# A change to a kernel

A Trainium2 kernel in raw Bass. Each change is traced through the code before it is run; then its result is given, and at the end why.

## The inputs

From the reference program:

~~~python
D_MODEL = 1024
BATCH = 1
SEQ = 256
DEPTH = 2
N_META = 16
D_MIX = D_MODEL
POOL_WIDTH = D_MIX // 4
POOL_WINDOWS = (2, 4, 8, 16)
POOL_GROUP = POOL_WIDTH // len(POOL_WINDOWS)
CONV_WIDTH = D_MIX // 4
CONV_K = 3
GLA_WIDTH = D_MIX // 2
GLA_HEADS = 4
GLA_DV = GLA_WIDTH // GLA_HEADS
GLA_DK = GLA_DV // 2
GLA_KW = GLA_HEADS * GLA_DK
GLA_GATE_RANK = 16
GLA_TAU = 16.0
GLA_CHUNK = 64
D_FF = 2816
FFN_RESID = 0.5
EPS = 1e-6
PROJ_SIZES = (POOL_WIDTH, CONV_WIDTH, CONV_WIDTH, CONV_WIDTH, GLA_KW, GLA_KW, GLA_WIDTH, GLA_GATE_RANK, GLA_WIDTH)
D_PROJ = sum(PROJ_SIZES)
kernel_name = 'hymba_pool_conv_gla_macaron_block'
_drawn_inputs = setup_inputs
def setup_inputs(seed: int = 0) -> dict:
    key = jax.random.key(seed)
    ks = jax.random.split(key, 22)
    f32 = jnp.float32
    nrm = lambda k, shape, s: jax.random.normal(k, shape, f32) * s
    gain = lambda k, shape: 1.0 + 0.02 * jax.random.normal(k, shape, f32)
    return {
        'x': nrm(ks[0], (BATCH, SEQ, D_MODEL), 1.0),
        'meta': nrm(ks[1], (N_META, D_MODEL), 1.0),
        'ffn1_pre': gain(ks[2], (DEPTH, D_MODEL)),
        'ffn1_post': gain(ks[3], (DEPTH, D_MODEL)),
        'ffn1_wg': nrm(ks[4], (DEPTH, D_MODEL, D_FF), D_MODEL ** -0.5),
        'ffn1_wu': nrm(ks[5], (DEPTH, D_MODEL, D_FF), D_MODEL ** -0.5),
        'ffn1_wd': nrm(ks[6], (DEPTH, D_FF, D_MODEL), D_FF ** -0.5),
        'mix_pre': gain(ks[7], (DEPTH, D_MODEL)),
        'mix_post': gain(ks[8], (DEPTH, D_MODEL)),
        'w_in': nrm(ks[9], (DEPTH, D_MODEL, D_PROJ), D_MODEL ** -0.5),
        'pool_w': nrm(ks[10], (DEPTH, len(POOL_WINDOWS), POOL_GROUP, POOL_GROUP), POOL_GROUP ** -0.5),
        'pool_scale': gain(ks[11], (DEPTH, POOL_WIDTH)),
        'conv_w': nrm(ks[12], (DEPTH, CONV_K, CONV_WIDTH), CONV_K ** -0.5),
        'gla_w2': nrm(ks[13], (DEPTH, GLA_GATE_RANK, GLA_KW), GLA_GATE_RANK ** -0.5),
        'gla_b2': nrm(ks[14], (DEPTH, GLA_KW), 0.01),
        'gla_norm': gain(ks[15], (DEPTH, GLA_WIDTH)),
        'w_out': nrm(ks[16], (DEPTH, D_MIX, D_MODEL), D_MIX ** -0.5),
        'ffn2_pre': gain(ks[17], (DEPTH, D_MODEL)),
        'ffn2_post': gain(ks[18], (DEPTH, D_MODEL)),
        'ffn2_wg': nrm(ks[19], (DEPTH, D_MODEL, D_FF), D_MODEL ** -0.5),
        'ffn2_wu': nrm(ks[20], (DEPTH, D_MODEL, D_FF), D_MODEL ** -0.5),
        'ffn2_wd': nrm(ks[21], (DEPTH, D_FF, D_MODEL), D_FF ** -0.5),
    }
def setup_inputs(seed=0):
    import zlib
    import numpy as np
    out = dict(_drawn_inputs(seed))
    spreads = {}
    factors = {'ffn1_post': 3.232,
     'mix_post': 2.691,
     'pool_scale': 12.181,
     'gla_b2': 8.0,
     'gla_norm': 13.593,
     'ffn2_pre': 4.072,
     'ffn2_post': 16.417}
    for name, (base, spread) in spreads.items():
        noise = np.random.default_rng([zlib.crc32(name.encode()), seed]).standard_normal(out[name].shape)
        drawn = base * np.exp(spread * noise) if base else spread * noise
        out[name] = __import__('jax').numpy.asarray(drawn.astype(out[name].dtype))
    for name, factor in factors.items():
        out[name] = (out[name] * factor).astype(out[name].dtype)
    return out
~~~

## The kernel

This version passes the check below. Parts that the changes do not touch are left out, as marked.

~~~python
from contextlib import ExitStack
import numpy as np
import concourse.bass as bass
from concourse import mybir
ALU = mybir.AluOpType
ACT = mybir.ActivationFunctionType
F32 = mybir.dt.float32
F32R = mybir.dt.float32r
I32 = mybir.dt.int32
U32 = mybir.dt.uint32
P = 128
NMETA = 16
# ... lines 13 to 17 left out
HEADS = 4
# ... lines 19 to 38 left out
def shape_constants(T):
# ... lines 40 to 42 left out
    for g, w in enumerate(POOL_WINDOWS):
        at = P + (g // 2) * T
        c[(g % 2) * 64:(g % 2) * 64 + 64, at:at + T] = 1.0 / np.minimum(t + 1, w)
    s, t = np.arange(P)[:, None] % 32, np.arange(32)[None, :]
    at = P + 2 * T
# ... lines 48 to 52 left out
def trunk(nc, x, meta, ffn1_pre, ffn1_post, ffn1_wg, ffn1_wu, ffn1_wd, mix_pre, mix_post, w_in,
# ... lines 54 to 56 left out
    T = SEQ + NMETA
    DEPTH = w_in.shape[0]
# ... lines 59 to 62 left out
    for layer in range(DEPTH):
        for kind in ("ffn1", "mix", "ffn2"):
            last = layer == DEPTH - 1
            phases.append(dict(
                kind=kind, layer=layer, u0=u0, b=len(phases),
# ... lines 68 to 72 left out
    NB = len(phases)
    def weights(ph):
        wg, wu, wd = (ffn1_wg, ffn1_wu, ffn1_wd) if ph["kind"] == "ffn1" else (ffn2_wg, ffn2_wu, ffn2_wd)
# ... lines 76 to 78 left out
    with ctx:
        def sb(name, shape, dt=F32):
            return ctx.enter_context(nc.sbuf_tensor(name, shape, dt))
        def sem(name):
            return ctx.enter_context(nc.semaphore(name))
# ... lines 84 to 94 left out
        w_glow = sb("w_glow", [P, DEPTH * KT, NMETA])
        ones = sb("ones", [P, T])
        par = sb("par", [P, P])
        r_pre = sb("r_pre", [P, T])
        eps = sb("eps", [P, 1])
        tables = sb("tables", [P, 32])
        w2 = sb("w2", [NMETA, DEPTH, 256])
# ... lines 102 to 107 stand in the diff
        stats = mean4[:, 0:24].rearrange("p (t n) -> p t n", t=2)
        moments, last_ms, last_rms, last_inv = (mean4[:, 24 + 4 * i:28 + 4 * i].rearrange("p (t n) -> p t n", t=2)
                                                for i in range(4))
        def mask(n, rows, cols):
            at = P + 2 * T + n * 32
            return cst[0:rows, at:at + cols].bitcast(U32)
        ffn_floats = 2 * FT * T + 8 * T
        PAD = 16
        mix_floats = (6 * 2 + 4 * 4 + 2 * HEADS + 4 + 2 + 8) * T + 1536 + 8 * 32 + 4 * TAIL + 2 * (2 + T) + 2 * T // BASE
# ... lines 117 to 139 left out
        la = place("la", [P, 2, T])
# ... lines 141 to 143 left out
        kd = place("kd", [P, 2, 2, T])
        v_tok = place("v_tok", [P, 3, 512])
        s_all = place("s_all", [P, 2, HEADS, T])
# ... lines 147 to 156 left out
        r_sq = g_out[:, 3, :]
        v_end = v_tok[:, 2, P:2 * P]
        inv_dec = lt
# ... lines 160 to 165 stand in the diff
                                 for i in range(3))
        ps = ctx.enter_context(nc.psum_tensor("ps", [P, 8, 512], F32))
        raw_in = [sem(f"raw_in{i}") for i in range(RING)]
# ... lines 169 to 190 left out
        xh_ready = sem("xh_ready")
        xl_ready = sem("xl_ready")
        sq_ready = sem("sq_ready")
# ... lines 194 to 200 stand in the diff
        post_bc = sem("post_bc")
        eps_set = sem("eps_set")
        dve = sem("dve")
# ... lines 204 to 209 left out
        pair_out = sem("pair_out")
        sq_pair = sem("sq_pair")
        sq_used = sem("sq_used")
        sq_acc = sem("sq_acc")
        sq_step = sem("sq_step")
        sq_half = sem("sq_half")
        sq_sum = sem("sq_sum")
        ss_post = sem("ss_post")
        done_out = sem("done_out")
        last_gain_in = sem("last_gain_in")
        tok_mm = sem("tok_mm")
        tok_ms = sem("tok_ms")
# ... lines 222 to 249 left out
        o_inv = sem("o_inv")
        og_done = sem("og_done")
        o_bc = sem("o_bc")
# ... lines 253 to 255 left out
        glow_out = sem("glow_out")
# ... lines 257 to 274 left out
        def load_rows(eng, name, src, per, landed):
# ... lines 276 to 280 left out
            eng.dma_start(par_rows[r0:r0 + DEPTH * per, :], by_tile).then_inc(landed, 16)
        def f32(ap):
            return ap.bitcast(F32)
        def quarters(x_, t0):
            return x_[:, t0:T].rearrange("p (j t) -> p j t", j=4)
# ... lines 286 to 289 left out
        def spread(ph_t0, n):
            w = (T - ph_t0) // 4
            src = ps[:, 4:8, 0:w]
            return src if n == 1 else src.unsqueeze(1).to_broadcast([P, n, 4, w])
# ... lines 294 to 398 left out
        def _(act):
# ... lines 400 to 409 left out
            def high(slot, n, arrived, free):
                act.wait_ge(raw_in[slot], arrived)
                act.wait_ge(unit_used, free)
                act.activation(w_hi[:, slot, 0:n], raw[:, slot, 0:n], ACT.Copy).then_inc(unit_hi, 1)
# ... lines 414 to 421 left out
            def pair_evac(blk, pair, bank, t0, sem_, count):
                src = ps[:, bank:bank + 2, 0:T - t0]
                mix = phases[blk]["kind"] == "mix"
                if pair < 3:
# ... lines 426 to 428 left out
                    act.activation(f[:, 2 * pair:2 * pair + 2, t0:T], src, ACT.Copy).then_inc(pair_out, 1)
# ... lines 430 to 437 left out
            def high_x(kk):
                act.wait_ge(h_ready, kk + 1)
                act.activation(x_hi[:, kk, :], h[:, kk, :], ACT.Copy, scale=col("ffn1_pre", 0, kk)).then_inc(xh_ready, 1)
            def first_high():
                tiles = lambda w: w[:, 0].rearrange("p (s n) -> p s n", s=2)[:, :, 512:1024]
                act.wait_ge(raw_in[0], 32)
                act.activation(tiles(w_hi), tiles(raw), ACT.Copy).then_inc(unit_hi, 1)
            def first_part(s_, arrived):
                act.wait_ge(arrived, 16)
                act.activation(w_hi[:, 0, 1024 * s_:1024 * s_ + 512], raw[:, 0, 1024 * s_:1024 * s_ + 512], ACT.Copy)\
# ... lines 448 to 464 left out
            for ph in phases:
                u0, layer, bnd, t0 = ph["u0"], ph["layer"], ph["b"], ph["t_in"]
                if bnd:
                    split_h(bnd, {"ffn1": "ffn1_pre", "mix": "mix_pre", "ffn2": "ffn2_pre"}[ph["kind"]], layer, t0)
                w4 = (T - t0) // 4
# ... lines 470 to 479 stand in the diff
                    fi = ph["f"]
                    def group(parity, ua, i4, i32, idx, dst, first=False):
                        high(ua % RING, UNIT, i32 + 32 * (ua // RING + 1), i4 + (ua + 1))
# ... lines 483 to 489 left out
                        act.activation(dst, up[:, parity, :, t0:T], ACT.Copy).then_inc(hid_hi_ready, 1)
# ... lines 491 to 496 left out
                    if bnd == NB - 1:
# ... lines 498 to 516 left out
                else:
                    m, t1 = ph["m"], ph["t_out"]
# ... lines 519 to 528 left out
                    def scores_out(j):
                        act.wait_ge(job_mm, JOBS * m + j + 1)
                        bank = job_bank(j)
                        if j < JOBS - 2:
                            bs = 2 * BASE << (j - 1)
                            hf = bs // 2
                            for o in range(0, P, bs):
                                src = ps[o:o + hf, bank:bank + 2, 0:4 * hf].rearrange("p r (g t) -> p r g t", g=4)
                                dst = s_all[o:o + hf, :, :, o + hf:o + bs].rearrange("p c (a r) t -> p r (c a) t", r=2)
                                last = act.activation(dst, src, ACT.Copy)
                        elif j == JOBS - 2:
                            last = act.activation(
                                s_all[:, 0, :, P:2 * P].rearrange("p (a r) t -> p r a t", r=2),
                                ps[:, bank:bank + 2, 0:2 * P].rearrange("p r (a t) -> p r a t", a=2), ACT.Copy)
                        else:
                            for c, at in ((0, 2 * P), (1, P)):
                                src = ps[:, bank:bank + 2, 2 * TAIL * c:2 * TAIL * (c + 1)]
                                last = act.activation(
# ... lines 547 to 553 stand in the diff
                    act.activation(lt[:, :, :], la[:, :, :], ACT.Abs).then_inc(lt_step, 1)
                    act.wait_ge(lt_step, 3 * m + 1)
                    act.activation(lt[:, :, :], lt[:, :, :], ACT.Exp, scale=-1.0).then_inc(lt_step, 1)
# ... lines 557 to 561 left out
                    act.activation(v[:, 0:2, :], ps[:, 6:8, 0:T], ACT.Copy)
                    act.activation(v_end[:, 0:64].rearrange("p (h t) -> p h t", h=2), ps[:, 6:8, T - 32:T],
                                   ACT.Copy).then_inc(v_out, 1)
# ... lines 565 to 568 left out
                    act.activation(v[:, 2:4, :], ps[:, 0:2, 0:T], ACT.Copy)
                    act.activation(v_end[:, 64:128].rearrange("p (h t) -> p h t", h=2), ps[:, 0:2, T - 32:T],
                                   ACT.Copy).then_inc(v_out, 1)
# ... lines 572 to 574 left out
                    for ch in range(2):
                        act.activation(v_tok[:, ch, :], ps[:, ch, :], ACT.Copy)
                    act.activation(v_tok[:, 2, 0:P], ps[:, 6, 0:P], ACT.Copy).then_inc(vt_out, 1)
# ... lines 578 to 586 left out
                    for o in range(0, P, 32):
                        last = act.activation(s_all[o:o + 32, :, :, o:o + 32].rearrange("p c (a r) t -> p r (c a) t", r=2),
                                              s_c[o:o + 32], ACT.Copy)
# ... lines 590 to 593 left out
                    def high_y(dst, src, **kw):
                        act.activation(dst, src, ACT.Copy, **kw).then_inc(y_hi, 1)
                    act.wait_ge(pool_mm, m + 1)
                    for a in range(2):
                        high_y(yq_hi[:, a, t1:T], ps[:, 2 + a, t1:T], scale=col("pool_scale", layer, a))
# ... lines 599 to 602 left out
                    for a in range(2):
                        act.wait_ge(y_ready, 6 * m + a + 1)
                        high_y(yq_hi[:, 2 + a, t1:T], c_cu[:, a, t1:T])
                    for p_ in range(2):
                        act.wait_ge(o_mm, 2 * m + p_ + 1)
                        act.activation(o_sq2[:, p_, :, t1:T], ps[:, 4 + 2 * p_:6 + 2 * p_, t1:T], ACT.Square)\
                           .then_inc(o_sq, 1)
                    act.wait_ge(o_sum, m + 1)
                    act.activation(la[:, 0, t1:T], ps[:, 3, t1:T], ACT.Sqrt, bias=eps[:, :], scale=1.0 / P)\
                       .then_inc(o_root, 1)
                    load_table(ACT.Silu)
                    for n in range(2):
                        act.wait_ge(m_evac, EVACS * m + OUT[("g0", "g1")[n]])
# ... lines 616 to 622 stand in the diff
                    ahead(13)
                    ahead(14)
                    load_table(ACT.Sqrt)
                    ahead(15)
                    for pair in range(2):
                        pair_evac(bnd, pair, 2 * pair, t1, unit_used, last_of(ph, 11))
                    ahead(16)
                    pair_evac(bnd, 2, 4, t1, half_done, m + 1)
                    pair_evac(bnd, 3, 6, t1, unit_used, last_of(ph, 13))
                t_end = ph["t_out"] if ph["kind"] == "mix" else t0
                act.wait_ge(ss_post, bnd + 1)
                w4 = (T - t_end) // 4
                act.activation(mean4[:, 0:w4], ps[:, 3, 0:w4], ACT.Sqrt, bias=eps[:, :],
                               scale=1.0 / D).then_inc(post_root, 1)
        @block.vector
        def _(v_):
# ... lines 639 to 649 left out
            def tok(r, a, t0):
                return r[:, t0:T].unsqueeze(1).to_broadcast([P, a, T - t0])
            def new_h(bnd, post, pre, layer, layer_pre, t0):
                def low_x(kk):
                    v_.wait_ge(xh_ready, 8 * bnd + kk + 1)
                    v_.scalar_tensor_tensor(x_lo[:, kk, t0:T], h[:, kk, t0:T], col(pre, layer_pre, kk),
                                            f32(x_hi[:, kk, t0:T]), ALU.mult, ALU.subtract).then_inc(xl_ready, 1)
# ... lines 657 to 662 left out
                def add(kk):
                    v_.wait_ge(dve, c[kk])
                    v_.scalar_tensor_tensor(h[:, kk, t0:T], f[:, kk, t0:T], col(post, layer, kk),
                                            h[:, kk, t0:T], ALU.mult, ALU.add).then_inc(h_ready, 1)
# ... lines 667 to 676 left out
                if phases[bnd]["kind"] == "mix":
                    v_.wait_ge(pre_inv, bnd + 1)
                    v_.wait_ge(glow_mm, phases[bnd]["m"] + 1)
                    w4 = T // 4
# ... lines 681 to 684 left out
                    last.then_inc(glow_out, 1)
                for kk in range(6, KT):
                    low_x(kk)
            def invert(root, count, done, t0):
                w4 = (T - t0) // 4
                v_.wait_ge(root, count)
                v_.reciprocal(root4[:, 0:w4], mean4[:, 0:w4]).then_inc(done, 1)
            def last_rows(u0):
# ... lines 693 to 708 left out
                for tt in range(2):
# ... lines 710 to 714 left out
                    v_.scalar_tensor_tensor(last_ms[:, tt, 0:1], moments[:, tt, 0:1], moments[:, tt, 0:1],
                                            moments[:, tt, 1:2], ALU.mult, ALU.add).then_inc(tok_ms, 1)
# ... lines 717 to 736 left out
            v_.memset(ones[:, :], 1.0).then_inc(ones_set, 1)
# ... lines 738 to 755 left out
            def low_x(kk):
                v_.wait_ge(xh_ready, kk + 1)
                v_.scalar_tensor_tensor(x_lo[:, kk, :], h[:, kk, :], col("ffn1_pre", 0, kk),
                                        f32(x_hi[:, kk, :]), ALU.mult, ALU.subtract).then_inc(xl_ready, 1)
# ... lines 760 to 777 left out
            invert(pre_root, 1, pre_inv, 0)
            POST = {"ffn1": "ffn1_post", "mix": "mix_post", "ffn2": "ffn2_post"}
            PRE = {"ffn1": "ffn1_pre", "mix": "mix_pre", "ffn2": "ffn2_pre"}
            for ph in phases:
                u0, layer, bnd, t0 = ph["u0"], ph["layer"], ph["b"], ph["t_in"]
                low_unit(u0 + 3, UNIT)
                if ph["kind"] != "mix":
                    fi = ph["f"]
# ... lines 786 to 792 stand in the diff
                        v_.tensor_tensor(gate[:, parity, :, t0:T], ps[:, bank:bank + 2, 0:T - t0],
                                         tok(r_pre, 2, t0), ALU.mult).then_inc(gate_ready, 1)
                        v_.tensor_tensor(up[:, parity, :, t0:T], ps[:, bank + 2:bank + 4, 0:T - t0],
                                         tok(r_pre, 2, t0), ALU.mult).then_inc(up_evac, 1)
# ... lines 797 to 802 left out
                    if bnd == NB - 1:
                        last_rows(u0)
                        continue
                    for pair in range(KT // 2):
                        last_pair = pair == KT // 2 - 1
                        for j in range(4):
# ... lines 809 to 811 left out
                            elif j < 3 and bnd < NB - 1:
                                low_unit(u, UNIT)
                        if bnd == 0 and pair == 1:
                            other_parameters()
                            v_.wait_ge(glow_in, 16 * DEPTH)
                            c0 = C["mix_pre"][0]
                            v_.tensor_tensor(w_glow[:, :, :], w_glow[:, :, :],
                                             par[:, c0:c0 + DEPTH * KT].unsqueeze(2).to_broadcast([P, DEPTH * KT, NMETA]),
                                             ALU.mult).then_inc(glow_ready, 1)
                    t_end = t0
                else:
                    m, t_end = ph["m"], ph["t_out"]
                    t1, tz = t_end, proj_from(ph, "cc")
# ... lines 825 to 862 left out
                    def k_decay(j):
# ... lines 864 to 868 left out
                        v_.tensor_tensor(keys(kd[:, j % 2]), keys(k), keys(d), ALU.mult).then_inc(k_dec, 1)
                    def take_scores(j):
# ... lines 871 to 875 left out
                        last = v_.copy_predicated(
                            s_c[:, :, :, :], mask(j, P, 32).unsqueeze(1).unsqueeze(1).to_broadcast([P, 2, 4, 32]), src)
                        if j < TAILED:
                            last = v_.copy_predicated(
                                s_last[:, :, :], mask(j, P, 32)[:, TAIL:32].unsqueeze(1).to_broadcast([P, 2, TAIL]),
                                ps[:, bank:bank + 2, P:P + TAIL])
                        last.then_inc(cp_out, 1)
                    def low_y(n, kk, src):
                        v_.wait_ge(y_hi, 8 * m + n)
                        hi, lo = (yq_hi, yq_lo) if kk < 4 else (x_hi, x_lo)
                        v_.tensor_tensor(lo[:, kk, t1:T], src, f32(hi[:, kk, t1:T]), ALU.subtract).then_inc(y_lo, 1)
                    def out_of_psum(name, dst, bank, used, by=r_pre):
                        ta = proj_from(ph, name)
                        v_.wait_ge(unit_used, last_of(ph, used))
                        v_.tensor_tensor(dst[:, :, ta:T], ps[:, bank:bank + 2, ta:T], tok(by, 2, ta), ALU.mult)\
                          .then_inc(m_evac, 1)
                    v_.wait_ge(z_mm, m + 1)
                    for a in range(2):
                        last = v_.tensor_scalar(la[:, a, :], ps[:, 4 + a, 0:T], col("gla_b2", layer, a),
# ... lines 895 to 900 stand in the diff
                    out_of_psum("k", k[:, :, :], 2, 1, by=r_sq)
                    v_.wait_ge(lt_step, 3 * m + 3)
                    flat = lambda x_: x_[:, :, :].rearrange("p a t -> p (a t)")
                    c = mark(v_.scalar_tensor_tensor(flat(la), flat(la), 0.0, flat(lt), ALU.min, ALU.subtract))
                    v_.wait_ge(dve, c)
                    for a in range(2):
                        c = mark(v_.tensor_tensor_scan(b[:, a, :], ones[:, 0:T], la[:, a, :], 0.0, ALU.mult, ALU.add))
# ... lines 908 to 939 left out
                    for a in range(2):
                        v_.wait_ge(y_hi, 8 * m + a + 1)
                        v_.scalar_tensor_tensor(yq_lo[:, a, t1:T], ps[:, 2 + a, t1:T], col("pool_scale", layer, a),
                                                f32(yq_hi[:, a, t1:T]), ALU.mult, ALU.subtract).then_inc(y_lo, 1)
                    v_.wait_ge(m_evac, EVACS * m + OUT["cc"])
                    v_.wait_ge(unit_used, last_of(ph, 7))
                    v_.tensor_tensor(z_pad[:, :, 2 + tz:2 + T], ps[:, 0:2, tz:T], c_cu[:, :, tz:T], ALU.mult).then_inc(m_evac, 1)
                    v_.wait_ge(m_evac, EVACS * m + OUT["cu"])
                    for a in range(2):
                        c = mark(v_.tensor_scalar(c_cu[:, a, t1:T], z_pad[:, a, 2 + t1:2 + T], col("conv_w", layer, 4 + a),
                                                  None, ALU.mult))
                    for j in (1, 0):
                        for a in range(2):
                            v_.wait_ge(dve, c - 1)
                            c = mark(v_.scalar_tensor_tensor(c_cu[:, a, t1:T], z_pad[:, a, j + t1:j + T],
                                                             col("conv_w", layer, 2 * j + a), c_cu[:, a, t1:T],
                                                             ALU.mult, ALU.add))
                    for a in range(2):
                        v_.wait_ge(dve, c - 1 + a)
                        v_.tensor_tensor(c_cu[:, a, t1:T], c_cu[:, a, t1:T], c_b[:, a, t1:T], ALU.mult).then_inc(y_ready, 1)
                    ahead(10)
                    for a in range(2):
                        low_y(a + 3, 2 + a, c_cu[:, a, t1:T])
# ... lines 963 to 965 left out
                    v_.reciprocal(la[:, 1, t1:T], la[:, 0, t1:T]).then_inc(o_inv, 1)
                    def gated(a):
                        v_.wait_ge(g_silu, 2 * m + a // 2 + 1)
                        return v_.scalar_tensor_tensor(y_head[:, a, t1:T], ps[:, 4 + a, t1:T], col("gla_norm", layer, a),
                                                       g_out[:, a, t1:T], ALU.mult, ALU.mult)
                    gated(0)
                    gated(1)
                    out_of_psum("g1", g_out[:, 2:4, :], 0, 9)
# ... lines 974 to 982 stand in the diff
                    low_y(8, 7, y_head[:, 3, t1:T])
                    for j in range(12, 17):
                        ahead(j)
# ... lines 986 to 991 left out
                new_h(bnd + 1, POST[ph["kind"]], PRE[nx["kind"]], layer, nx["layer"], t_end)
        @block.gpsimd
        def _(pool):
# ... lines 995 to 1020 left out
            for ph in phases:
# ... lines 1022 to 1024 left out
                if ph["kind"] != "mix":
                    fi = ph["f"]
                    def group(parity, idx, dst_hi, dst_lo):
                        pool.wait_ge(silu_done, idx)
                        pool.wait_ge(up_evac, idx + 2)
                        pool.tensor_tensor(up[:, parity, :, t0:T], gate[:, parity, :, t0:T],
                                           up[:, parity, :, t0:T], ALU.mult).then_inc(hid_mul, 1)
# ... lines 1032 to 1101 left out
        def _(pe):
# ... lines 1103 to 1106 left out
            def unit(slot, count, view, k_list, m_list, bank, xs, t0, k_first, k_last, high=None, low=None,
                     m_sets=None, after=None, before_last=None, at=-1, between=None):
                pe.wait_ge(unit_lo, count)
                xh, xl = xs
                m_sets = m_sets or [m_list]
                def low_part(kk, kg, ms_):
                    pe.wait_ge(*low(kg))
# ... lines 1114 to 1117 left out
                for n, ms_ in enumerate(m_sets):
                    for kk, kg in enumerate(k_list):
# ... lines 1120 to 1122 left out
                        if high:
                            pe.wait_ge(*high(kg))
# ... lines 1125 to 1149 left out
            def add_tile(bank, src, t0, first, last):
                w4 = (T - t0) // 4
                for j in range(4):
                    ins = pe.matmul(ps[32 * j:32 * j + 32, bank, 0:w4], ones[:, 0:32],
                                    src[:, t0 + j * w4:t0 + (j + 1) * w4], start=first, stop=last)
                return ins
            def spread_roots(t0, done):
                w4 = (T - t0) // 4
                for j in range(4):
                    ins = pe.matmul(ps[:, 4 + j, 0:w4], ones[32 * j:32 * j + 1, 0:P], root4[32 * j:32 * j + 1, 0:w4],
                                    start=True, stop=True)
                ins.then_inc(done, 1)
            def sum_pairs(blk, t0):
                pe.wait_ge(sq_acc, blk + 1)
                if phases[blk]["kind"] == "mix":
                    pe.wait_ge(pair_out, 4 * blk + 2)
                add_tile(3, squares(blk, 0)[:, 0], t0, True, False)
                if phases[blk]["kind"] == "mix":
# ... lines 1168 to 1173 left out
                if n == 1:
                    last.then_inc(ss_post, 1)
            def opening(ph, view_of, t0):
# ... lines 1177 to 1189 stand in the diff
                                         stop=True)
                    last.then_inc(z_mm, 1)
                def with_low(j):
# ... lines 1193 to 1200 stand in the diff
                        for mm in range(4):
                            ta = first_token(mm)
                            last = pe.matmul(ps[:, mm, ta - t0:T - t0], view(w_hi, kk, mm), x_lo[:, kg, ta:T],
                                             start=False, stop=kg == KT - 1)
                    last.then_inc(unit_used, 1)
                def first_units():
                    def products(w, j, k_list):
                        view = view_of(j)
                        for kk in k_list:
                            kg = 4 * j + kk
                            pe.wait_ge(xh_ready, kg + 1)
                            for mm in range(4):
                                pe.matmul(ps[:, mm, 0:T], view(w, kk, mm), x_hi[:, kg, :],
                                          start=kg == 0 and w is w_hi, stop=False)
# ... lines 1215 to 1232 left out
                for j in range(2 if bnd else 0):
# ... lines 1234 to 1236 left out
                    for kk in range(4):
                        kg = 4 * j + kk
                        pe.wait_ge(xh_ready, 8 * bnd + kg + 1)
                        for mm in range(4):
                            ta = first_token(mm)
                            o = ps[:, mm, ta - t0:T - t0]
                            pe.matmul(o, view(w_hi, kk, mm), x_hi[:, kg, ta:T], start=kg == 0, stop=False)
                            pe.matmul(o, view(w_lo, kk, mm), x_hi[:, kg, ta:T], start=False, stop=False)
# ... lines 1245 to 1253 left out
                if ph["kind"] == "mix":
                    pe.wait_ge(glow_ready, 1)
                    w4 = T // 4
                    for kk in range(KT):
                        for j in range(4):
                            last = pe.matmul(ps[32 * j:32 * j + NMETA, 5, 0:w4], w_glow[:, ph["layer"] * KT + kk, :],
                                             h[:, kk, j * w4:(j + 1) * w4], start=kk == 0, stop=kk == KT - 1)
# ... lines 1261 to 1268 stand in the diff
            def last_down(d0, hid_tile, ups):
                def products(half, j, tt):
# ... lines 1271 to 1276 left out
                    for kk in range(nk):
                        kg = k0 + kk
                        if half == 0 and tt == 0:
                            pe.wait_ge(*hid_tile(kg))
                        pe.matmul(o, hid_hi[:, kg, rows_], w(w_hi, kk), start=kg == 0, stop=False)
                        pe.matmul(o, hid_lo[:, kg, rows_], w(w_hi, kk), start=False, stop=False)
                        last = pe.matmul(o, hid_hi[:, kg, rows_], w(w_lo, kk), start=False, stop=kg == FT - 1)
# ... lines 1284 to 1330 left out
            for ph in phases:
                u0, layer, bnd, t0 = ph["u0"], ph["layer"], ph["b"], ph["t_in"]
                xs = (x_hi, x_lo)
                if ph["kind"] != "mix":
                    fi = ph["f"]
                    def group(parity, ja, i4, idx):
                        pe.wait_ge(up_evac, idx)
                        for j in range(2):
                            u = u0 + ja + j
                            unit(u % RING, i4 + (u + 1 + RING), up_view(u % RING), range(4 * j, 4 * j + 4), range(4),
# ... lines 1341 to 1347 stand in the diff
                    d0 = u0 + UP_UNITS
                    hid = (hid_hi, hid_lo)
                    pe.wait_ge(up_evac, GROUPS * fi + GROUPS + 1)
                    def hid_tile(kg):
                        return (hid_lo_ready, GROUPS * fi + kg // 2 + 1 + 2)
                    if bnd == NB - 1:
                        last_down(d0, hid_tile, GROUPS * fi + GROUPS + 2)
                        continue
                    for pair in range(KT // 2):
# ... lines 1357 to 1363 left out
                        for j, nk in enumerate(DOWN_K):
# ... lines 1365 to 1368 left out
                            if pair == 3 and j == 3:
                                kw = dict(m_sets=[[0], [1]], after=[tile_done])
# ... lines 1371 to 1377 left out
                else:
                    m, t1 = ph["m"], ph["t_out"]
# ... lines 1380 to 1393 left out
                    def wait_out(name):
                        pe.wait_ge(m_evac, EVACS * m + OUT[name])
# ... lines 1396 to 1465 left out
                    for a in range(2):
                        last = pe.matmul(ps[:, 2 + a, t1:T], wp[:, layer, a, :], y_tmp[:, a, t1:T], start=True, stop=True)
# ... lines 1468 to 1474 left out
                    for hh in range(HEADS):
                        vv = v_tok[:, :, hh * P:(hh + 1) * P]
                        o = ps[:, 4 + hh]
                        pe.matmul(o[:, t1:T], vv[:, 0], s_all[:, 0, hh, t1:T], start=True, stop=False)
                        pe.matmul(o[:, P:T], vv[:, 1], s_all[:, 1, hh, 0:P + TAIL], start=False, stop=False)
                        rows_ = slice(32 * hh, 32 * hh + 32)
                        last = pe.matmul(o[:, 2 * P:T], v_tok[rows_, 2, 0:P], s_last[rows_, hh % 2], start=False, stop=True)
                        if hh % 2:
                            last.then_inc(o_mm, 1)
                    wait_out("cu")
                    part("g1", 0, 0, 4)
                    wait_out("g0")
                    for hh in range(HEADS):
                        pe.wait_ge(o_sq, 2 * m + hh // 2 + 1)
                        last = pe.matmul(ps[32 * hh:32 * hh + 32, 3, t1:T], ones[:, 0:32], o_sq2[:, hh // 2, hh % 2, t1:T],
                                         start=True, stop=True)
                    last.then_inc(o_sum, 1)
                    part("g1", 0, 4, KT)
                    def out_unit(j, bank, **kw):
                        u = u0 + j
# ... lines 1495 to 1512 stand in the diff
                    sum_tile(bnd, t1, 0)
                    sum_tile(bnd, t1, 1)
                stay_warm(2, 1)
# ... lines 1516 to 1519 left out
                spread_roots(t_end, post_bc)
# ... lines 1521 to 1524 left out
def kernel(**inputs):
# ... lines 1526 to 1530 left out
    args = [nc.dram_tensor(n, a.shape, mybir.dt.from_np(a.dtype), kind="ExternalInput").ap()
            for n, a in arrays.items()]
    out = nc.dram_tensor("out", inputs["x"].shape, F32, kind="ExternalOutput").ap()
# ... lines 1534 to 1536 left out
~~~

## The check

Each version is built for the chip and then run in the instruction-level simulator with its race detector on. The run must end, and the outputs must be finite and agree with the reference within bounds. A version can fail by a data race, a semaphore race, a deadlock, NaN or inf, wrong values, a read of memory that it has not written, or a refusal by the build. The simulator fills memory that was never written with NaN and refuses most reads of bytes that still belong to an earlier tile.

## Change 1, to the kernel above

~~~diff
--- before.py
+++ after.py
@@ -102,6 +102,8 @@
         wp = sb("wp", [P, DEPTH, 2, P])
         ident = cst[:, 0:P]
         inv_count = cst[:, P:P + 2 * T].rearrange("p (a t) -> p a t", a=2)
+        r_mem = nc.dram_tensor("r_mem", [NB, 4, T // 4], F32, kind="Internal").ap()
+        o_mem = nc.dram_tensor("o_mem", [DEPTH, HEADS, T], F32, kind="Internal").ap()
         sq_odd = sb("sq_odd", [P, 2, T])
         mean4 = sb("mean4", [P, T // 4])
         root4 = sb("root4", [P, T // 4])
@@ -160,6 +162,7 @@
         c_b = lt
         y_head = v
         o_sq2 = kd
+        o_inverse = kd[:, :, :, :].rearrange("p j a t -> p (j a) t")
         f_flat = f[:, :, :].rearrange("p k t -> p (k t)")
         n_win = 2 * (PAD + T)
         pool_in, win_a, win_b = (f_flat[:, i * n_win:(i + 1) * n_win].rearrange("p (a t) -> p a t", a=2)
@@ -194,7 +197,8 @@
         ss_pre = sem("ss_pre")
         pre_root = sem("pre_root")
         pre_inv = sem("pre_inv")
-        pre_bc = sem("pre_bc")
+        r_stored = sem("r_stored")
+        o_stored = sem("o_stored")
         r_pre_out = sem("r_pre_out")
         post_root = sem("post_root")
         post_inv = sem("post_inv")
@@ -470,10 +474,13 @@
                 act.wait_ge(ss_pre, bnd + 1)
                 act.activation(mean4[:, 0:w4], ps[:, 4, 0:w4], ACT.Sqrt, bias=eps[:, :],
                                scale=1.0 / D).then_inc(pre_root, 1)
+                act.wait_ge(pre_inv, bnd + 1)
+                act.dma_start(r_mem[bnd, :, 0:w4], root4[0:P:32, 0:w4]).then_inc(r_stored, 16)
                 if bnd:
                     high_unit(u0 + 3, UNIT)
-                act.wait_ge(pre_bc, bnd + 1)
-                act.activation(quarters(r_pre, t0), spread(t0, 1), ACT.Copy).then_inc(r_pre_out, 1)
+                act.wait_ge(r_stored, 16 * (bnd + 1))
+                act.dma_start(quarters(r_pre, t0), r_mem[bnd:bnd + 1, :, 0:w4].to_broadcast([P, 4, w4]))\
+                   .then_inc(r_pre_out, 16)
                 if bnd == 0:
                     high_unit(3, UNIT)
                 if ph["kind"] != "mix":
@@ -547,7 +554,7 @@
                                     s_all[:, c, :, at:at + TAIL].rearrange("p (a r) t -> p r a t", r=2),
                                     src.rearrange("p r (a t) -> p r a t", a=2), ACT.Copy)
                         last.then_inc(act_out, 1)
-                    act.wait_ge(r_pre_out, bnd + 1)
+                    act.wait_ge(r_pre_out, 16 * (bnd + 1))
                     act.activation(r_sq, r_pre[:, :], ACT.Square).then_inc(r2_out, 1)
                     act.preload_act_table_set("natural_log_exp_and_others")
                     act.wait_ge(z_out, m + 1)
@@ -616,7 +623,12 @@
                         act.activation(g_out[:, 2 * n:2 * n + 2, t1:T], g_out[:, 2 * n:2 * n + 2, t1:T], ACT.Silu)\
                            .then_inc(g_silu, 1)
                         if n == 0:
+                            act.wait_ge(o_inv, m + 1)
+                            act.dma_start(o_mem[m, :, t1:T], la[0:P:32, 1, t1:T]).then_inc(o_stored, 16)
                             ahead(12)
+                            act.wait_ge(o_stored, 16 * (m + 1))
+                            act.dma_start(o_inverse[:, :, t1:T], o_mem[m:m + 1, :, t1:T].to_broadcast([P, HEADS, T - t1]))\
+                               .then_inc(o_bc, 16)
                     for a in range(4):
                         act.wait_ge(y_ready, 6 * m + a + 3)
                         high_y(x_hi[:, 4 + a, t1:T], y_head[:, a, t1:T])
@@ -786,7 +798,7 @@
                     def group(parity, ua, i4, idx, first=False):
                         low(ua % RING, UNIT, i4 + (ua + 1))
                         if first:
-                            v_.wait_ge(r_pre_out, bnd + 1)
+                            v_.wait_ge(r_pre_out, 16 * (bnd + 1))
                         v_.wait_ge(unit_used, i4 + (ua + 2))
                         v_.wait_ge(hid_lo_ready, idx)
                         bank = 4 * parity
@@ -895,6 +907,7 @@
                                                 TAU * LOG_DECAY_MIN, ALU.add, ALU.max)
                     last.then_inc(z_out, 1)
                     v_.wait_ge(unit_used, last_of(ph, 1))
+                    v_.wait_ge(r_pre_out, 16 * (bnd + 1))
                     v_.scalar_tensor_tensor(q[:, :, t1:T], ps[:, 0:2, t1:T], 0.125, tok(r_pre, 2, t1), ALU.mult, ALU.mult)\
                       .then_inc(m_evac, 1)
                     v_.wait_ge(r2_out, m + 1)
@@ -974,9 +987,9 @@
                     gated(2)
                     gated(3).then_inc(og_done, 1)
                     v_.wait_ge(og_done, m + 1)
-                    v_.wait_ge(o_bc, m + 1)
+                    v_.wait_ge(o_bc, 16 * (m + 1))
                     for a in range(4):
-                        v_.tensor_tensor(y_head[:, a, t1:T], y_head[:, a, t1:T], ps[:, 4 + a, t1:T], ALU.mult)\
+                        v_.tensor_tensor(y_head[:, a, t1:T], y_head[:, a, t1:T], o_inverse[:, a, t1:T], ALU.mult)\
                           .then_inc(y_ready, 1)
                         if a > 0:
                             low_y(a + 4, 3 + a, y_head[:, a - 1, t1:T])
@@ -1177,13 +1190,8 @@
                 u0, bnd = ph["u0"], ph["b"]
                 def first_token(mm):
                     return ph["t_out"] if ph["kind"] == "mix" and mm < 2 else t0
-                def spread_pre():
-                    pe.wait_ge(pre_inv, bnd + 1)
-                    if ph["kind"] == "mix":
-                        pe.wait_ge(glow_out, ph["m"] + 1)
-                    spread_roots(t0, pre_bc)
                 def decay_gate():
-                    pe.wait_ge(r_pre_out, bnd + 1)
+                    pe.wait_ge(glow_out, ph["m"] + 1)
                     pe.wait_ge(mix_in, 48)
                     for a in range(2):
                         last = pe.matmul(ps[:, 4 + a, 0:T], w2[:, ph["layer"], a * P:(a + 1) * P], glow, start=True,
@@ -1193,8 +1201,6 @@
                     view = view_of((u0 + j) % RING)
                     for kk in range(4):
                         kg = 4 * j + kk
-                        if ph["kind"] == "mix" and kg == 2 or bnd == 0 and kg == 7:
-                            spread_pre()
                         if ph["kind"] == "mix" and kg == 5:
                             decay_gate()
                         pe.wait_ge(xl_ready, 8 * bnd + kg + 1)
@@ -1261,8 +1267,6 @@
                     last.then_inc(glow_mm, 1)
                 if bnd:
                     with_low(0)
-                    if ph["kind"] != "mix":
-                        spread_pre()
                     with_low(1)
                 else:
                     with_low(1)
@@ -1341,7 +1345,7 @@
                                  4 * parity, xs, t0, 0, KT - 1)
                     pe.wait_ge(up_evac, GROUPS * fi + 1)
                     opening(ph, up_view, t0)
-                    pe.wait_ge(r_pre_out, bnd + 1)
+                    pe.wait_ge(pre_root, bnd + 1)
                     with pe.Fori(0, GROUPS // 2) as i:
                         for g in (1, 2):
                             group(g % 2, 2 * g, i * 4, i * 2 + (GROUPS * fi + g + 1))
@@ -1495,18 +1499,12 @@
                         kh = 4 * (j % 2)
                         unit(u % RING, u + 1 + RING, k_view(u % RING, 4, 512), range(kh, kh + 4), range(4),
                              bank, xs if kh else (yq_hi, yq_lo), t1, 0, KT - 1, **kw)
-                    def spread_o():
-                        pe.wait_ge(o_inv, m + 1)
-                        pe.wait_ge(og_done, m + 1)
-                        for hh in range(HEADS):
-                            last = pe.matmul(ps[:, 4 + hh, t1:T], ones[32 * hh:32 * hh + 1, 0:P],
-                                             la[32 * hh:32 * hh + 1, 1, t1:T], start=True, stop=True)
-                        last.then_inc(o_bc, 1)
                     pe.wait_ge(o_root, m + 1)
                     y_waits = dict(high=lambda kg: (y_hi, 8 * m + kg + 1), low=lambda kg: (y_lo, 8 * m + kg + 1))
-                    out_unit(10, 0, m_sets=[[2, 3], [0, 1]], between=lambda: wait_out("g1"), before_last=spread_o, at=2,
+                    out_unit(10, 0, m_sets=[[2, 3], [0, 1]], between=lambda: wait_out("g1"),
                              **y_waits)
                     out_unit(11, 0, **y_waits)
+                    pe.wait_ge(og_done, m + 1)
                     out_unit(12, 4)
                     out_unit(13, 4, m_sets=[[0, 1], [2], [3]], after=[half_done, tile_done])
                     sum_pairs(bnd, t1)
~~~

### Trace

1. The hunks in order:
- h1: DRAM `r_mem [NB,4,T//4]` and `o_mem [DEPTH,HEADS,T]`.
- h2: `o_inverse`, a view of `kd` as `[P,4,T]`.
- h3: `pre_bc` replaced by `r_stored` and `o_stored`.
- h4: ACT waits `pre_inv`, stores `root4` rows 0,32,64,96, then loads them broadcast into `r_pre`; `r_pre_out` now rises by 16.
- h5, h7, h8: the three waits on `r_pre_out` become multiples of 16, one of them new, before `q`.
- h6: ACT stores `la[0:P:32,1]`, then loads `o_inverse`; `o_bc` rises by 16.
- h9: the final multiply reads `o_inverse` instead of PSUM banks 4 to 7.
- h10 to h12: `spread_pre` is gone; `decay_gate` waits `glow_out`.
- h13: PE waits `pre_root` before the ffn groups.
- h14: `spread_o` is gone; a wait on `og_done` stands before `out_unit(12, 4)`.

2. Do the shapes and values of the r path match? T = 272, so for t0 = 0, w4 = 68. `add_tile` puts quarter j's sums in partitions 32j to 32j+31, and `reciprocal(root4[:, 0:w4], ...)` covers all partitions. Rows 0, 32, 64 and 96 are therefore the four quarters. The store is [4,68] to [4,68]; the load is `[1,4,w4]` broadcast to `[P,4,w4]`, and `quarters(r_pre, t0)` is [128,4,68]. For t0 = 16, w4 = 64 on both sides. Only bytes just written in row `bnd` are read. The values are those that `spread_roots` produced.

3. Is the DMA operand legal? `root4[0:P:32, ...]` steps partitions in dim 0 only. The Trainium skill's DMA rules say that the DGE takes the partition from dim 0 and object to partition steps in later dims, so this form is within the rule. A repeated source is allowed as a broadcast. Both ends are F32, so there is no cast, which would need GpSimd. Neither DMA touches PSUM.

4. Is the load ordered after the store? The queue alone would not order them. `act.wait_ge(r_stored, 16 * (bnd + 1))` stands between: 16 at bnd 0, 32 at bnd 1, 16·NB at the last. One store is in flight at a time.

5. Can `root4` be overwritten under the store? Its next writer is the post inversion on DVE, which waits for `post_root`. ACT issues that activation after its own wait on `r_stored`, so the bytes have been read. The glow scaling only reads.

6. Can the load overwrite `r_pre` while the former phase reads it? The readers are DVE multiplies and the ACT Square. The Square raises `r2_out`, which DVE waits on before `k`. DVE reaches the next `pre_inv` reciprocal after all of these in its FIFO, and ACT waits on `pre_inv` before the store. That chain closes the overlap, and it also orders successive increments of `r_pre_out` after the earlier waits.

7. Who reads `r_pre` without a wait? In ffn, `if first:` waits 16(bnd+1), and DVE's later groups follow it. In mix, the new wait precedes `q`; ACT's Square has its own. The later `out_of_psum` calls follow on DVE. Lines left out might hold another wait, but none is printed.

8. Does ACT's earlier wait on `pre_inv` deadlock? At bnd > 0, ACT stalls before `high_unit(u0 + 3)`. DVE's `invert` needs `pre_root`, which ACT has raised. `low_unit(u0 + 3, UNIT)` on DVE opens the next phase's body, after the `new_h` that feeds it, and the lows that `new_h` waits on need `xh_ready`, raised in `split_h` before. At bnd 0, `high_unit(3)` already came after `pre_bc`, itself behind `pre_inv`. No cycle appears in the printed lines.

9. What went with `spread_pre`? It held the waits on `pre_inv` and `glow_out`, and kept banks 4 to 7 in use. `decay_gate` writes banks 4 and 5. Bank 4 is read by the ACT Sqrt, bank 5 by the glow scaling. DVE raises `glow_out` after `v_.wait_ge(pre_inv, bnd + 1)` and `glow_mm`; `pre_inv` follows `pre_root`. Thus the new `pe.wait_ge(glow_out, ph["m"] + 1)` covers both banks, although it names only one.

10. In ffn, is `pre_root` enough for group 1? It writes banks 4 to 7. Its `up_evac` wait in the first trip is GROUPS·fi+2, the same for every phase's opening offset, so it does not wait for group 0. The remaining reader is the Sqrt of bank 4, whose completion is `pre_root`. Banks 5 to 7 held the preceding post spread; DVE reads that before `h_ready`, `xh_ready` follows it, and PE waits on `xh_ready` in the opening. At bnd 0 no post spread exists. The ACT copy that read banks 4 to 7 has been removed along with its guard.

11. The o path: rows 32·hh of `la[:,1]` are head hh, since the sums go to `ps[32 * hh:32 * hh + 32, 3, ...]`. Head hh lands in `o_inverse[:, hh]`, and column a multiplies `y_head[:, a]`, as bank 4+a did. Shapes are [4,T−t1] and [P,4,T−t1].

12. Is `kd` free? `o_sq2` fills all of it. PE's last read raises `o_sum`; ACT waits on it before Sqrt, then `o_root`, the reciprocal, `o_inv`, the store, `o_stored`, the load. Every read of the squares precedes the load. Could later users overwrite it before DVE reads it? The first finished outputs of the phase come from `out_unit(11)`, which waits on `y_hi` and `y_lo` up to 8m+8; these follow all four `y_ready` multiplies. Evacuation and squares come after that. Next-phase use is later still. `la` is safe too, since ACT waits on `o_stored`.

13. Does h6 deadlock? ACT waits for `o_inv` after raising the first `g_silu`. DVE's reciprocal stands ahead of `gated(0)` and needs `o_root`, raised earlier. `g1` evacuation needs only the first `g_silu` and PE units. The load is issued before ACT waits for `g1`. DVE waits `o_bc` after `og_done`, which needs the second `g_silu`; ACT raises that without needing `o_bc`. It closes.

14. Removed with `spread_o`: waits on `o_inv` and `og_done`. Banks 4 to 7 now hold o until DVE's `gated` reads finish. `pe.wait_ge(og_done, m + 1)` precedes `out_unit(12, 4)`, and ACT's Squares were awaited through `o_sq`. `between` is kept, guarding banks 0 and 1; `before_last` and `at` fall back to declared defaults.

15. Build side: no SBUF tensor is added. NB, DEPTH and HEADS are defined before use. `kd` is placed without a dtype, as is `la`, an fp32 matmul operand; `place` itself is left out.

16. Nothing fails on the printed lines. The riskiest access is the DMA into `o_inverse` over `kd`, closed by `act.wait_ge(o_sum, m + 1)` through `o_inv` before it and by `v_.wait_ge(o_bc, 16 * (m + 1))` after it. What remains is a stale wait in the omitted lines or an unseen builder rule. The forecast is a pass.

Verdict before the run: it passes the check (chance of passing: 85 in 100).

### Result

The version passed the check. It also gave the right result on a Trainium2 chip.

## Why change 1 passed

A near version failed with a semaphore race:

~~~text
SemaphoreRace: PE (I-3310) waits for semaphore $137 r_pre_out >= 1, which can be met part-way through Activation (I-680) (incremented it to 16): on hardware the wait may pass before all of it has landed.
~~~

From that version to this one (the hunks that bear on the fault; 9 others are left out):

~~~diff
--- before.py
+++ after.py
@@ -473,8 +475,8 @@
                 act.activation(mean4[:, 0:w4], ps[:, 4, 0:w4], ACT.Sqrt, bias=eps[:, :],
                                scale=1.0 / D).then_inc(pre_root, 1)
+                act.wait_ge(pre_inv, bnd + 1)
+                act.dma_start(r_mem[bnd, :, 0:w4], root4[0:P:32, 0:w4]).then_inc(r_stored, 16)
                 if bnd:
                     high_unit(u0 + 3, UNIT)
-                act.wait_ge(pre_inv, bnd + 1)
-                act.dma_start(r_mem[bnd, :, 0:w4], root4[0:P:32, 0:w4]).then_inc(r_stored, 16)
                 act.wait_ge(r_stored, 16 * (bnd + 1))
                 act.dma_start(quarters(r_pre, t0), r_mem[bnd:bnd + 1, :, 0:w4].to_broadcast([P, 4, w4]))\
@@ -553,5 +555,5 @@
                                     src.rearrange("p r (a t) -> p r a t", a=2), ACT.Copy)
                         last.then_inc(act_out, 1)
-                    act.wait_ge(r_pre_out, bnd + 1)
+                    act.wait_ge(r_pre_out, 16 * (bnd + 1))
                     act.activation(r_sq, r_pre[:, :], ACT.Square).then_inc(r2_out, 1)
                     act.preload_act_table_set("natural_log_exp_and_others")
@@ -792,5 +799,5 @@
                         low(ua % RING, UNIT, i4 + (ua + 1))
                         if first:
-                            v_.wait_ge(r_pre_out, bnd + 1)
+                            v_.wait_ge(r_pre_out, 16 * (bnd + 1))
                         v_.wait_ge(unit_used, i4 + (ua + 2))
                         v_.wait_ge(hid_lo_ready, idx)
@@ -901,4 +908,5 @@
                     last.then_inc(z_out, 1)
                     v_.wait_ge(unit_used, last_of(ph, 1))
+                    v_.wait_ge(r_pre_out, 16 * (bnd + 1))
                     v_.scalar_tensor_tensor(q[:, :, t1:T], ps[:, 0:2, t1:T], 0.125, tok(r_pre, 2, t1), ALU.mult, ALU.mult)\
                       .then_inc(m_evac, 1)
@@ -1183,11 +1191,6 @@
                 def first_token(mm):
                     return ph["t_out"] if ph["kind"] == "mix" and mm < 2 else t0
-                def spread_pre():
-                    pe.wait_ge(pre_inv, bnd + 1)
-                    if ph["kind"] == "mix":
-                        pe.wait_ge(glow_out, ph["m"] + 1)
-                    spread_roots(t0, pre_bc)
                 def decay_gate():
-                    pe.wait_ge(r_pre_out, bnd + 1)
+                    pe.wait_ge(glow_out, ph["m"] + 1)
                     pe.wait_ge(mix_in, 48)
                     for a in range(2):
@@ -1347,5 +1346,5 @@
                     pe.wait_ge(up_evac, GROUPS * fi + 1)
                     opening(ph, up_view, t0)
-                    pe.wait_ge(r_pre_out, bnd + 1)
+                    pe.wait_ge(pre_root, bnd + 1)
                     with pe.Fori(0, GROUPS // 2) as i:
                         for g in (1, 2):
~~~

The easiest place to break is the count on `r_pre_out`. Its producer was one ACT copy adding 1; it is now a DMA, `.then_inc(r_pre_out, 16)`.

The Trainium skill states the rule: a DMA's semaphore rises piecewise, and only the full 16 means that all data landed. The message applies it to the near version, where PE waits for `r_pre_out >= 1`, which can be met part-way through Activation (I-680).

The threshold 1 is `bnd + 1` at bnd 0, an ffn phase, so the wait named is likely `pe.wait_ge(r_pre_out, bnd + 1)` after `opening`. The ACT, DVE and `decay_gate` waits there had the same form.

In the passing version the DVE and ACT waits read `16 * (bnd + 1)`. PE no longer waits on the DMA: `pe.wait_ge(pre_root, bnd + 1)` guards bank 4 through a compute increment of 1, and `decay_gate` uses `glow_out`. That last change ends the path from `r_pre_out` through `z_mm` to DVE, so the new wait before `q` carries the order.

In the original kernel `bnd + 1` was sound because each copy added exactly 1. Stale `r_pre` on a chip under the old DVE and ACT thresholds is likely; not run.

The trace in hindsight. Step 7 decided it, with step 4: each printed reader of `r_pre` has a wait at 16(bnd+1) ahead of it, and the load follows the full `r_stored` count. Step 10 then covers the line of the near version's message, showing that `pre_root` suffices for bank 4. Step 9 rests partly on left-out lines, since the glow scaling's read of bank 5 is not printed. Step 10 leans on the unseen starting count of `up_evac`, and step 15 on the unseen `place`. The result settles the doubts of step 16: no omitted stale wait and no builder refusal appeared, and the chip run gave the right result.

To carry over. When a semaphore's producer changes from a compute instruction to a DMA, check every wait on it, on all engines, for a full multiple of 16. Where a wait is moved to another semaphore, check that readers which relied on it indirectly gain their own.
